# A change to a kernel

A Trainium2 kernel in raw Bass. Each change is traced through the code before it is run; then its result is given, and at the end why.

## The inputs

From the reference program:

~~~python
D_MODEL = 1024
BATCH = 1
SEQ = 256
DEPTH = 1
CONV_A_WIDTH = 512
CONV_A_K = 3
DN_HEADS = 8
DN_DK = 128
DN_DV = 128
DN_CONV_K = 5
CHUNK = 64
DN_QK = DN_HEADS * DN_DK
DN_VW = DN_HEADS * DN_DV
N_BRANCH = 2
D_FF = 2816
N_MOD = 9
EPS = 1e-6
SPLIT_SIZES = (
    CONV_A_WIDTH,
    CONV_A_WIDTH,
    CONV_A_WIDTH,
    2 * DN_QK + DN_VW,
    DN_VW,
    4 * DN_HEADS,
    N_BRANCH * D_MODEL,
)
IN_COLS = sum(SPLIT_SIZES)
SPLIT_OFFSETS = tuple(int(v) for v in np.cumsum(SPLIT_SIZES)[:-1])
DEPTH_2 = 2
N_MIXERS = 2
N_ATTN_LAYERS = (DEPTH_2 + 1) // 2
N_MLSTM_LAYERS = DEPTH_2 // 2
DA_HEADS = 8
DA_HEAD_DIM = 64
DA_V_DIM = 2 * DA_HEAD_DIM
DA_PROJ = 3 * DA_HEADS * 2 * DA_HEAD_DIM
Q_BLOCK = 128
REL_BUCKETS = 32
REL_MAX_DIST = 128
ML_HEADS = 4
ML_V_DIM = D_MODEL // ML_HEADS
ML_QK_DIM = ML_V_DIM // 2
ML_CHUNK = 64
CONV_WIDTH = 4
ML_QK_WIDTH = 2 * ML_HEADS * ML_QK_DIM
ML_V_WIDTH = ML_HEADS * ML_V_DIM
D_FF_2 = 4 * D_MODEL
_drawn_inputs = setup_inputs
def setup_inputs(seed=0):
    out = dict(first_inputs(seed))
    for name, value in second_inputs(seed + 1).items():
        if name != "x":
            out[name + "_2"] = value
    return out
def setup_inputs(seed=0):
    import zlib
    import numpy as np
    out = dict(_drawn_inputs(seed))
    spreads = {}
    factors = {'norm_ffn1': 4.169,
     'dn_norm': 8.0,
     'norm_ffn2': 7.014,
     'attn_lambda_q1_2': 8.0,
     'mlstm_norm_2': 2.844,
     'mlstm_b_i_2': 64.0,
     'mlstm_conv_b_2': 33.446,
     'mlstm_head_norm_2': 3.848}
    for name, (base, spread) in spreads.items():
        noise = np.random.default_rng([zlib.crc32(name.encode()), seed]).standard_normal(out[name].shape)
        drawn = base * np.exp(spread * noise) if base else spread * noise
        out[name] = __import__('jax').numpy.asarray(drawn.astype(out[name].dtype))
    for name, factor in factors.items():
        out[name] = (out[name] * factor).astype(out[name].dtype)
    return out
~~~

## The kernel

This version passes the check below. Parts that the changes do not touch are left out, as marked.

~~~python
from contextlib import ExitStack
import concourse.bass as bass
import numpy as np
from concourse import mybir
F32 = mybir.dt.float32
F32R = mybir.dt.float32r
ALU = mybir.AluOpType
ACT = mybir.ActivationFunctionType
AX = mybir.AxisListType
P = 128
S = 256
D = 1024
KD = D // P
FF = 2816
KF = FF // P
NMOD = 9
# ... lines 17 to 20 left out
HG = 4
NEG = -1e30
# ... lines 23 to 33 left out
B_ADA, CONV_A = 128, 200
# ... lines 35 to 37 left out
def constants():
# ... lines 39 to 43 left out
    low = (half == 0)
# ... lines 45 to 65 left out
def constants2():
# ... lines 67 to 78 left out
    after = np.where(k[None, :] >= q[:, None], 0.0, NEG)
# ... lines 80 to 90 left out
        self.engine, self.sem, self.n = engine, sem, 0
    def link(self, instruction):
        instruction.then_inc(self.sem, 1)
        self.n += 1
        self.engine.wait_ge(self.sem, self.n)
class Follow:
    def __init__(self, engine, sem):
        self.engine, self.sem, self.n = engine, sem, {}
    def next(self, name, steps=1):
        self.n[name] = self.n.get(name, 0) + steps
        self.engine.wait_ge(self.sem(name), self.n[name])
class Plan:
    def __init__(self):
        self.slab, self.slabs, self.loads, self.sums, self.key = {}, [], [], {}, []
        self.uses, self.due = [0, 0, 0, 0], []
        self.shared, self.seen = {}, {0: 0, 1: 0, 10: 0}
    def weight(self, key, w, k0, nk, col, wide=False):
# ... lines 108 to 112 left out
        self.due = []
# ... lines 114 to 117 left out
        elif key[0] in PAIRED:
# ... lines 119 to 132 left out
    def ada(self, p, late=True, halves=(0, 1)):
# ... lines 134 to 140 left out
    def bank(self, *key):
        return self.sums[key]
# ... lines 143 to 151 left out
    plan.ada(1, False, halves=(0,))
    plan.due = [("ada", 3)]
# ... lines 154 to 189 left out
    for kind, key in FIRST + FILL:
# ... lines 191 to 224 left out
    for kind, j in MSLABS:
# ... lines 226 to 232 left out
BY_VECTOR = (4, 5, 6, 7, 8, 17)
# ... lines 234 to 262 left out
def build(nc, A, out):
# ... lines 264 to 272 left out
    with ctx:
# ... lines 274 to 291 left out
        prm = sm("prm", [P, 3 * P])
        modc = sm("modc", [P, NMOD * KD])
# ... lines 294 to 312 left out
        def cs(name):
            a, n = C_at[name]
            return cst[:, a:a + n]
# ... lines 316 to 349 left out
        vns = at("vns", [P, HG, P], F32, dl + 32 * KB)
# ... lines 351 to 392 left out
        def row_at(p):
            return arow[4 if p == 13 else p % 2 + (2 if p in (14, 15) else 0)]
# ... lines 395 to 398 left out
        def bank(i):
            return ps[i][:, :]
# ... lines 401 to 403 left out
        def s(name):
            if name not in SEM:
                SEM[name] = ctx.enter_context(nc.semaphore(name))
            return SEM[name]
        raw_loaded = [s(f"raw_loaded{r}") for r in range(SLOTS)]
        bank_free = {b: s(f"bank_free{b}") for b in (0, 1, 5, 6, 10, 13)}
# ... lines 410 to 415 left out
        TB, TX, TAB, TE, TG, TGN, TBN, TGS, TEG, TED, TES = range(11)
# ... lines 417 to 436 left out
        def raw_half(n, h):
            w, k0, nk, col, wide = plan.slabs[n]
# ... lines 439 to 468 left out
        def _(sp):
            def load(i):
                kind, n = plan.loads[i]
                r = i % SLOTS
                if i >= SLOTS:
                    before, m = plan.loads[i - SLOTS]
                    if before == "ada":
                        p, a = divmod(m, 2)
                        if p in BY_VECTOR:
                            sp.wait_ge(s("row_sums"), 2 * BY_VECTOR.index(p) + a + 1)
# ... lines 479 to 489 left out
                w, k0, nk, col, wide = plan.slabs[n]
# ... lines 491 to 527 left out
        def _(pool):
            pool.memset(cpad, 0.0).then_inc(s("cpad_zero"), 1)
            for n in range(LAST + 1):
# ... lines 531 to 537 left out
                if plan.key[n][0] == "aqkv" and 4 <= AQKV.index(plan.key[n][1]) < 8:
# ... lines 539 to 541 left out
                    for k in (2 * c, 2 * c + 1):
                        g = prm[:, NRM["final"] + k:NRM["final"] + k + 1]
# ... lines 544 to 548 left out
        def _(pe):
            def open_bank(*key):
                b, before = plan.bank(*key)
                if before:
                    pe.wait_ge(bank_free[b], before)
                for other, n in plan.shared.get(key, ()):
                    pe.wait_ge(bank_free[other], n)
                return b
            def ada_sums(p, halves=(0, 1)):
                b = open_bank("ada", p) if 0 in halves else plan.bank("ada", p)[0]
                for a in halves:
                    r = arrived(pe, ("ada", 2 * p + a))
                    for k in range(4):
                        mm = pe.matmul(bank(b)[32 * k:32 * k + 32, :], cpad[:, 4 * a + k, :], raw4[r][:, k, :],
                                       start=(a == 0), stop=(a == 1), skip_group_check=True)
                    mm.then_inc(s("ada_sums"), 1)
            def mod_sums(p):
                if p in BY_VECTOR:
                    pe.wait_ge(s("row_sums"), 2 * BY_VECTOR.index(p) + 2)
                else:
                    b, before = plan.bank("ada", p)
# ... lines 570 to 577 stand in the diff
                i = (2 * n + h) % HALVES
                sem, count = low_ready(n, h)
                ks = range(0, 4) if wide else kparts(nk)[h]
                if h == 0:
                    pe.wait_ge(sem, count)
                by_tile = ready and ready[2] == 1
                for m, kt in [(m, kt) for kt in ks for m in range(2)] if by_tile else [(m, kt) for m in range(2) for kt in ks]:
# ... lines 585 to 592 left out
                    if b >= 10:
                        o = bank(b - 10 + m)
                        pe.matmul(two(b - 10 + m), x, z, start=(first and kt == ks.start), stop=False,
                                  skip_group_check=True)
                        mm = pe.matmul(o[:, 0:S], y, z[:, 0, :], start=False, stop=(last and kt == ks.stop - 1),
                                       skip_group_check=True)
                        continue
                    for q, (a, c) in enumerate(((x, 0), (x, 1), (y, 0))):
                        mm = pe.matmul(bank(b)[:, m * S:(m + 1) * S], a, z[c] if type(z) is tuple else z[:, c, :],
                                       start=(first and m == 0 and kt == ks.start and q == 0),
                                       stop=(last and kt == ks.stop - 1 and q == 2), skip_group_check=True)
# ... lines 604 to 620 left out
            def warm(n):
                for _ in range(n):
                    pe.matmul(bank(7), cs("ident"), cst[:, 0:512], start=True, stop=True, skip_group_check=True)
            def squares(norm, tiles=(0, 1, 6, 7)):
# ... lines 625 to 627 left out
                for k in (0, 1) if norm in LATE[:-1] else tiles:
# ... lines 629 to 631 left out
                    if norm == "final2":
                        for t in range(2):
                            mm = pe.matmul(bank(2)[:, t:t + 1], uf[:, k, t * P:(t + 1) * P], cs("ones")[:, 0:1],
                                           start=(k == 0 and t == 0), stop=last, skip_group_check=True)
                        continue
                    mm = pe.matmul(bank(2)[:, 0:S], cs("ones"), uf[:, k, :], start=(k == 0), stop=last,
                                   skip_group_check=True)
                    if norm == "attn":
                        mm = pe.matmul(bank(2)[:, S:2 * S], cs("ones"), sq2[0][:, k, :], start=False, stop=last,
                                       skip_group_check=True)
# ... lines 642 to 744 left out
            def mixer():
# ... lines 746 to 759 left out
                for b, key in ((5, ("ada", 13)), (6, ("mod", 13))):
                    pe.wait_ge(bank_free[b], plan.bank(*key)[1] + 1)
                for hh in range(2):
                    def fill(place):
                        for _ in range(FILLS[hh].get(place, 0)):
                            next(pieces)
# ... lines 766 to 768 left out
                follow.next("d_dp")
# ... lines 770 to 781 left out
            def gate_sums():
                pe.wait_ge(s("g_ready"), 1)
                pe.matmul(bank(4)[:, 0:16], cs("m01"), tk(TGN)[:, 0:16], start=True, stop=True)
                pe.matmul(bank(4)[:, 16:32], cs("m23"), tk(TGN)[:, 16:32], start=True, stop=True)
                for c, m in enumerate(("block", "lowones", "highones")):
                    mm = pe.matmul(bank(4)[:, 32 + 32 * c:64 + 32 * c], cs(m), tk(TGN), start=True, stop=True)
                mm.then_inc(s("g_ps"), 1)
            def spread(hh):
                pe.wait_ge(s("g_dp"), hh + 1)
                for j in range(2):
                    mm = pe.matmul(bank(2 + j), cs("block"), dec[:, 2 * j:2 * j + 2].rearrange("q n h c -> q (n h c)"),
                                   start=True, stop=True)
                mm.then_inc(s("g_pd"), 1)
# ... lines 795 to 802 stand in the diff
                        for side in range(2):
                            c = 3 - p if side else p
                            kc = chunk(qkv[:, HD + H[h], :], c)
                            o = (p * HG + h) * CH
# ... lines 807 to 809 left out
                mm.then_inc(s("d_pd"), 1)
                def turned(b, base):
                    for p in range(2):
                        for h in range(HG):
                            mm = pe.transpose(bank(b + p)[:, h * P:(h + 1) * P], pslice(qkv[:, base + H[h], :], p), idn)
# ... lines 815 to 820 stand in the diff
                    for h in range(HG):
                        o = 8 + p * HG + h
                        mm = pe.matmul(bank(2)[:, o:o + 1], pslice(sqq[:, h, :], p), cs("ones")[:, 0:1],
                                       start=True, stop=True)
                mm.then_inc(s("d_pa"), 1)
                fill("a1b")
                fill("a2")
                def over(rows, n):
                    return rows if n < 2 else SIDES[1 - SIDES.index(rows)]
                def pieces(b, left, right, into, out_of):
                    for q in range(2):
                        for h in range(HG):
                            for rows in SIDES:
                                for j in range(2):
# ... lines 835 to 839 left out
                                    if q == 1 and h == HG - 1 and rows == SIDES[1]:
                                        mm.then_inc(s("d_pa" if b == 4 else "d_pd"), 1)
                stay = lambda rows, n: rows
                unit = lambda rows, n, h: cs("ident")[rows, rows]
                follow.next("d_dp")
# ... lines 845 to 851 left out
                follow.next("d_dp")
                for j in range(2):
                    follow.next("d_ap")
                for level in range(5):
                    if level:
                        for j in range(2):
                            follow.next("d_dp")
                    pieces(4, bmat, unit, over, stay)
                    if not level:
                        follow.next("d_dp")
                    pieces(6, amat, lambda rows, n, h: bmat[rows, n, h, :], over, stay)
                    fill(f"p{level}")
                    for j in range(2):
                        follow.next("d_ap")
                        follow.next("d_dp")
                    pieces(2, tmat, lambda rows, n, h: pcs[rows, n, h, :], stay, over)
                    fill(f"l{level}")
                for j in range(2):
                    follow.next("d_dp")
                for n in range(4):
                    p = PAIR[n]
                    fill(f"s{n}a")
                    if n:
                        for b, base in ((2, HD), (3, 0)):
                            follow.next("d_dp")
# ... lines 877 to 883 left out
                            mm.then_inc(s("d_pd" if b == 2 else "d_pa"), 1)
                    fill(f"s{n}b")
                    follow.next("d_dp")
                    for h in range(HG):
                        for rows in SIDES:
                            mm = pe.matmul(bank(4)[rows, h * P:(h + 1) * P], bmat[rows, n, h, :], rr[rows, h, :],
# ... lines 890 to 897 stand in the diff
                                mm = pe.matmul(bank(6 + d)[:, h * P:(h + 1) * P], ktm[rows, p, h, :], vns[rows, h, :],
                                               start=True, stop=True)
                        mm.then_inc(s("d_pd"), 1)
                    follow.next("d_ap")
# ... lines 902 to 905 left out
                    mm.then_inc(s("d_pd"), 1)
# ... lines 907 to 910 left out
                for p in range(2):
                    follow.next("d_dp")
                    for h in range(HG):
                        mm = pe.transpose(bank(2 + p)[:, h * P:(h + 1) * P], oacc[:, p, h, :], idn)
                    mm.then_inc(s("d_pd"), 1)
            def attention():
                def evicted(j):
                    b, before = plan.bank("aqkv", j)
                    pe.wait_ge(bank_free[b], before + 1)
# ... lines 920 to 929 left out
                def values(g):
# ... lines 931 to 933 left out
                    for t in range(2):
                        for i in range(2):
                            mm = pe.transpose(bank(4)[:, (2 * t + i) * P:(2 * t + i + 1) * P],
                                              qa[:, 16 + 2 * g + i, t * P:(t + 1) * P], cs("ident"))
                    mm.then_inc(s("a_vT"), 1)
                def turned(h):
# ... lines 940 to 942 left out
                    for j, o in enumerate((256, 0, 128)):
                        mm = pe.transpose(bank(6)[:, j * P:(j + 1) * P], aa[h % 2][:, o:o + P], cs("ident"))
# ... lines 945 to 955 left out
                def out_turned(part):
                    pe.wait_ge(s("a_on"), part + 1)
                    for h in range(4):
                        for t in range(2):
                            mm = pe.transpose(bank(OUT_BANKS[part][h // 2])[:, (h % 2) * S + t * P:(h % 2) * S + (t + 1) * P],
                                              otm[:, t, 4 * part + h, :], cs("ident"))
                        if h % 2:
                            mm.then_inc(s("a_oT"), 1)
                def after(t):
# ... lines 965 to 1025 left out
            def mlstm():
# ... lines 1027 to 1033 left out
                def values(h):
                    b, before = plan.bank("mvo", h)
                    pe.wait_ge(bank_free[b], before + 1)
# ... lines 1037 to 1094 left out
                def after(t):
# ... lines 1096 to 1150 left out
        def _(act):
# ... lines 1152 to 1174 left out
            def row_out(p):
# ... lines 1176 to 1179 left out
                act.copy(row_at(p), bank(b)).then_inc(bank_free[b], 1)
# ... lines 1181 to 1195 left out
            def shifted(name):
                first = 8 * SPLIT.index(name)
                shift = {"ffn1": 0, "mix": 3, "ffn2": 6}[name]
                for k in range(KD):
# ... lines 1200 to 1202 left out
                    if name == "ffn1" and k % 4 == 0:
                        b, before = plan.bank("mod", k // 4)
                        act.wait_ge(bank_free[b], before + 1)
# ... lines 1206 to 1208 left out
            def fresh(name, key, c):
                b, before = plan.bank(*key)
                act.wait_ge(bank_free[b], before + 1)
# ... lines 1212 to 1224 left out
            def ffn(name, norm_name, then):
# ... lines 1226 to 1234 left out
                for i in range(11):
# ... lines 1236 to 1243 left out
                    act.wait_ge(bank_free[ba], before_a + 1)
# ... lines 1245 to 1257 left out
            def evict(key, dst, f=None):
# ... lines 1259 to 1261 left out
                op.then_inc(bank_free[b], 1)
# ... lines 1263 to 1308 left out
            def take(kind, key, after):
                if kind == "qkv":
                    hh, j = key
                    n = 6 * hh + j
                    if n >= 2:
                        act.wait_ge(s("conv_done"), n - 1)
                        act.wait_ge(s("silu_done"), n - 1)
                    b, _ = plan.bank(kind, key)
                    filled((kind, key))
                    act.copy(pad[n % 2][:, :, 2:2 + S], two(b))
                    k = CONV_DN + 48 + 8 * (j // 2) + HG * hh + 2 * (j % 2)
                    for m in range(2):
                        op = act.activation(cacc[n % 2][:, m, :], two(b)[:, m, :], ACT.Copy, scale=prm[:, k + m:k + m + 1])
                    op.then_inc(bank_free[b], 1)
                elif kind == "c":
                    evict((kind, key), yaf[:, 2 * key:2 * key + 2, :])
                elif kind == "b":
                    b, before = plan.bank(kind, key)
                    act.wait_ge(bank_free[b], before + 1)
                    sl = slice(2 * key, 2 * key + 2)
                    act.copy(ya_hl[:, sl, 0, :], yaf[:, sl, :]).then_inc(s("ya_hi_ready"), 1)
                elif kind == "z":
                    evict((kind, key), zs[key // 2][:, 2 * (key % 2):2 * (key % 2) + 2, :], ACT.Silu)
                elif kind == "ga":
                    act.wait_ge(s("ya_ready"), 2)
                    act.wait_ge(s("brow_out"), 16)
                    evict((kind, key), yao[key // 2][:, 2 * (key % 2):2 * (key % 2) + 2, :], ACT.Sigmoid)
                elif kind == "gb":
                    evict((kind, key), gb[key // 2][:, 2 * (key % 2):2 * (key % 2) + 2, :], ACT.Sigmoid)
                if after:
# ... lines 1339 to 1355 stand in the diff
                        split_hi(n + 1, 1)
                    if kind == "ya":
                        before = None
                    yield
                if before:
                    after = take(*before, after)
                if after:
                    silu(*after)
            def mixer():
# ... lines 1365 to 1368 left out
                for i in range(HEADSTART):
# ... lines 1370 to 1394 left out
                    if i == 7:
# ... lines 1396 to 1401 left out
                        act.activation(tk(TED), tk(TED), ACT.Exp).then_inc(s("eg_ready"), 1)
# ... lines 1403 to 1405 left out
                    def fill(place):
                        for _ in range(FILLS[hh].get(place, 0)):
                            next(pieces)
# ... lines 1409 to 1427 left out
            def delta(hh, fill):
                def b4(i):
# ... lines 1430 to 1433 left out
                for p in range(2):
                    follow.next("d_pa")
                    act.copy(ktm[:, p, :, :], b4(4 + p)).then_inc(s("d_ap"), 1)
# ... lines 1437 to 1442 left out
                fill("a2")
# ... lines 1444 to 1447 left out
                for p in range(2):
                    follow.next("d_pa")
                    op = act.copy(vtm[:, p, :, :], b4(2 + p))
# ... lines 1451 to 1457 left out
                for n in range(4):
                    fill(f"s{n}a")
                    if n:
                        follow.next("d_pa")
                        for h in range(HG):
                            e = tk(TEG).rearrange("q (n h) -> q n h", n=4)[:, n, hh * HG + h:hh * HG + h + 1]
# ... lines 1464 to 1470 stand in the diff
                    filled(("ga", 3))
                    heads_hi(0)
                fill("e0")
# ... lines 1474 to 1603 left out
            def mlstm():
# ... lines 1605 to 1634 left out
                def gate(h):
                    b, before = plan.bank("mvo", 4 + h)
                    act.wait_ge(bank_free[b], before + 1)
# ... lines 1638 to 1706 left out
        def _(dve):
            chain = Chain(dve, s("dve_order"))
            link = chain.link
            mul, add, sub = ALU.mult, ALU.add, ALU.subtract
# ... lines 1711 to 1721 left out
                    .then_inc(low_ready(n + 1, 0)[0], 1)
            def filled(key):
                dve.wait_ge(halves_done, 2 * plan.slab[key] + 2)
# ... lines 1725 to 1732 stand in the diff
                r = arrived(dve, ("ada", 2 * p + a))
                if a == 0:
                    dve.wait_ge(s("mod_sums"), turn(p) - 1)
                else:
                    dve.wait_ge(s("row_sums"), done)
                row = row_at(p)
                for k in range(4):
                    x, c = raw4[r][:, k, :], cpad[:, 4 * a + k, 0:1]
                    op = (dve.scalar_tensor_tensor(row, x, c, row, mul, add) if a or k else
# ... lines 1742 to 1750 left out
            def summed(name, c):
# ... lines 1752 to 1754 left out
                op = dve.tensor_tensor(uf[:, 0:2, :], uf[:, 0:2, :], uf[:, 2 * c:2 * c + 2, :], add)
                if name == "attn":
                    op = dve.tensor_tensor(sq2[0], sq2[0], sq2[c], add)
# ... lines 1758 to 1762 left out
            def gains(name):
                g = prm[:, NRM[name]:NRM[name] + KD]
                if name in MODS:
                    link(dve.scalar_tensor_tensor(gcol[:, 0:KD], mod_at(MODS[name] + 1), 1.0, g, add, mul))
# ... lines 1767 to 1771 left out
            def low(name, c):
# ... lines 1773 to 1779 left out
            def shifted_low(name, k):
                dve.wait_ge(s("u_hi_ready"), 8 * SPLIT.index(name) + k + 1)
                dve.scalar_tensor_tensor(u_lo[:, k, :], uf[:, k, :], mod_at(MODS[name])[:, k:k + 1],
                                         u_hi[:, k, :].bitcast(F32), add, sub).then_inc(s("u_ready"), 1)
# ... lines 1784 to 1798 left out
            def total(key, dst):
# ... lines 1800 to 1803 left out
                op.then_inc(bank_free[b], 1)
                dve.wait_ge(bank_free[b], before + 1)
            def residual(key, c, then, gate=None, factor=None):
# ... lines 1807 to 1825 left out
                op.then_inc(bank_free[b], 1)
                dve.wait_ge(bank_free[b], before + 1)
# ... lines 1828 to 1902 left out
            def take(kind, key, low):
                if low is not None:
                    ya_low(low)
                if kind == "ya":
                    ya_out(key, 1)
                    return None
                b, before = plan.bank(kind, key)
                if kind == "qkv":
                    hh, j = key
                    n = 6 * hh + j
                    dve.wait_ge(bank_free[b], before + 1)
                    if n >= 2:
                        dve.wait_ge(s("silu_done"), n - 1)
                    conv(n, 0)
                elif kind == "v":
                    bc, before_c = plan.bank("c", key)
                    dve.wait_ge(bank_free[bc], before_c + 1)
                    filled((kind, key))
                    sl = slice(2 * key, 2 * key + 2)
                    dve.tensor_tensor(cv[:, sl, 1:1 + S], yaf[:, sl, :], two(b), mul).then_inc(bank_free[b], 1)
                    dve.wait_ge(bank_free[b], before + 1)
                elif kind == "b":
                    filled((kind, key))
                    y = yaf[:, 2 * key:2 * key + 2, :]
                    dve.tensor_tensor(y, y, two(b), mul).then_inc(bank_free[b], 1)
                    return key
                return None
            def ya_out(j, h):
                b, before = plan.bank("ga", 2 * j + h)
                dve.wait_ge(bank_free[b], before + 1)
# ... lines 1933 to 1935 left out
                dve.tensor_tensor(y, y, two(b), mul).then_inc(bank_free[b], 1)
            def conv(n, m):
                k = 8 * (n % 6 // 2) + HG * (n // 6) + 2 * (n % 2) + m
                y = cacc[n % 2][:, m, :]
                for t in (0, 1, 3, 4):
                    w = prm[:, CONV_DN + 24 * t + k:CONV_DN + 24 * t + k + 1]
                    x = pad[n % 2][:, m, t:t + S]
                    op = dve.scalar_tensor_tensor(y, x, w, y, mul, add)
# ... lines 1944 to 1947 left out
            def conv_a(t):
                for m in range(4):
                    w = prm[:, CONV_A + 4 * t + m:CONV_A + 4 * t + m + 1]
                    x = cv[:, m, t:t + S]
                    op = (dve.tensor_scalar(yaf[:, m, :], x, w, None, mul) if t == 0 else
                          dve.scalar_tensor_tensor(yaf[:, m, :], x, w, yaf[:, m, :], mul, add))
                link(op)
            def ya_low(j):
                sl = slice(2 * j, 2 * j + 2)
                dve.wait_ge(s("ya_hi_ready"), j + 1)
                dve.tensor_tensor(ya_hl[:, sl, 1, :], yaf[:, sl, :], ya_hl[:, sl, 0, :].bitcast(F32), sub)\
                    .then_inc(s("ya_ready"), 1)
            def fill_pieces(items):
                before, low, due, rest = None, None, None, None
                for kind, key in items:
                    if kind in ("ada", "row", "mod"):
# ... lines 1964 to 1972 stand in the diff
                    elif low is not None:
                        ya_low(low)
                        low = None
# ... lines 1976 to 1981 left out
                    if rest is not None:
                        conv(rest, 1)
                        rest = None
                    if due is not None:
                        mod_out(due)
                        due = None
# ... lines 1988 to 1992 left out
                if before:
                    low = take(*before, low)
                    if before[0] == "qkv":
                        conv(6 * before[1][0] + before[1][1], 1)
            def mixer():
# ... lines 1998 to 2006 left out
                dve.tensor_reduce(lam[:, 0:2], lamv[:, 0:2, :], AX.X, add).then_inc(s("a_lam"), 1)
                pieces = fill_pieces(FIRST + FILL)
                for i in range(HEADSTART):
# ... lines 2010 to 2012 left out
                    if i == 4:
                        decay_rows(0)
                        dve.wait_ge(s("a_elam"), 1)
                        link(dve.tensor_tensor(lam[:, 4:5], lam[:, 3:4], lam[:, 2:3], sub))
                        link(dve.tensor_scalar(lam[:, 4:5], lam[:, 4:5], -LAMBDA_INIT, None, add))
                        link(dve.tensor_scalar(lam[:, 6:7], prm[:, SUBLN:SUBLN + 1], 1.0 - LAMBDA_INIT, None, mul))
                    if i == 7:
                        dve.wait_ge(s("gs_ready"), 1)
                        dve.wait_ge(s("eg_ready"), 1)
                        dve.tensor_tensor(tk(TED), bank(4)[:, 32:64], tk(TGS), sub).then_inc(s("dg_ready"), 1)
# ... lines 2023 to 2029 left out
                    def fill(place):
                        for _ in range(FILLS[hh].get(place, 0)):
                            next(pieces)
# ... lines 2033 to 2036 left out
                for j in range(4):
# ... lines 2038 to 2041 left out
                    dve.tensor_tensor(mt, gb[j // 2][:, sl, :], two(b), mul).then_inc(bank_free[b], 1)
                    dve.wait_ge(bank_free[b], before + 1)
                    x = yao[j // 2][:, sl, :]
                    dve.tensor_tensor(x, x, mt, add).then_inc(s("mg_f"), 1)
# ... lines 2046 to 2075 left out
            def wide(x, w):
                return x[:, :, None].broadcast_to([P, HG, w])
            def over(x, m):
                return x[:, None, :].broadcast_to([P, m, CH])
            def decay_rows(hh):
                dve.wait_ge(s("g_ready"), 1)
                for n in range(4):
                    op = dve.tensor_tensor(dec[:, n], wide(of(TGN, hh)[:, n], CH), over(cs("c01" if n < 2 else "c23"), HG), mul)
                op.then_inc(s("g_dp"), 1)
            def decay_logits(hh):
                dve.wait_ge(s("g_pd"), hh + 1)
                for n in range(4):
                    src = bank(2 + n // 2)[:, (n % 2) * S:(n % 2 + 1) * S].rearrange("q (h c) -> q h c", h=HG)
                    op = dve.tensor_tensor(dec[:, n], src, wide(of(TGS, hh)[:, n], CH), sub)
                link(op)
                for n in range(4):
                    op = dve.tensor_tensor(dec[:, n], dec[:, n], over(cs("neg01" if n < 2 else "neg23"), HG), add)
# ... lines 2093 to 2098 left out
            def delta(hh, fill):
                hs = slice(hh * HG, hh * HG + HG)
                t4 = lambda r: of(r, hh)
                flat = lambda x: x.rearrange("q n h c -> q (n h) c")
                ssk, rk = tk(TX)[:, 16:24], tk(TX)[:, 24:32]
                follow.next("d_pd")
                own = flat(tmpc)[:, 0:2 * HG]
                link(dve.tensor_tensor(own, bank(6).rearrange("q (m c) -> q m c", c=CH), over(cs("identc"), 2 * HG), mul))
                link(dve.tensor_reduce(ssk, own, AX.X, add))
                dve.tensor_scalar(ssk, ssk, EPS, None, add).then_inc(s("ssk_ready"), 1)
# ... lines 2109 to 2111 left out
                dve.tensor_tensor(t4(TRK)[:, 0:2], t4(TBN)[:, 0:2], r2, mul)
                dve.tensor_tensor(t4(TRK)[:, 2], t4(TBN)[:, 2], r2[:, 1], mul)
                link(dve.tensor_tensor(t4(TRK)[:, 3], t4(TBN)[:, 3], r2[:, 0], mul))
                dve.wait_ge(s("g_ad"), hh + 1)
                for n in range(4):
                    op = dve.tensor_tensor(decb[:, n], dec[:, n], wide(t4(TRK)[:, n], CH), mul)
# ... lines 2118 to 2122 left out
                link(op)
                dve.memset(cc[:, 3:4], 0.0).then_inc(s("d_dp"), 1)
                lv = cs("levels").rearrange("q (l c) -> q l c", l=6)
                link(dve.tensor_tensor(flat(tmpc), flat(pcs), over(lv[:, 0], 4 * HG), mul))
# ... lines 2127 to 2138 stand in the diff
                link(dve.reciprocal(rs[:, 8:16], rs[:, 8:16]))
                link(dve.tensor_scalar(rs[:, 8:16], rs[:, 8:16], float(P) ** -0.5, None, mul))
                link(dve.tensor_tensor(tk(TX)[:, 8:16], rs[:, 8:16], rs[:, 8:16], mul))
                fill("a5")
                for level in range(5):
                    mask = lv[:, level + 1:level + 2, :].broadcast_to([P, 2 * HG, CH])
                    for j in range(2):
                        follow.next("d_pd")
                        dve.tensor_tensor(flat(pcs[:, 2 * j:2 * j + 2]), bank(6 + j).rearrange("q (m c) -> q m c", c=CH),
                                          mask, mul).then_inc(s("d_dp"), 1)
                    fill(f"p{level}")
                    for j in range(2):
                        follow.next("d_pd")
                        x = flat(bmat[:, 2 * j:2 * j + 2])
                        dve.tensor_tensor(x, x, bank(2 + j).rearrange("q (m c) -> q m c", c=CH), sub)\
                            .then_inc(s("d_dp"), 1)
                    if level == 4:
                        follow.next("d_ad")
                        dve.tensor_tensor(rr, vtm[:, PAIR[0]], wide(nk[:, PAIR[0]], P), mul).then_inc(s("d_dp"), 1)
                    fill(f"l{level}")
                def squared(p):
                    link(dve.tensor_tensor(osq[:, p], oacc[:, p], oacc[:, p], mul))
                    link(dve.tensor_reduce(tk(TX, 8)[:, HG * p:HG * p + HG], osq[:, p], AX.X, add))
                for n in range(4):
                    p = PAIR[n]
                    fill(f"s{n}a")
                    if n:
                        link(dve.tensor_tensor(t1, vtm[:, p], wide(nk[:, p], P), mul))
                        follow.next("d_pd")
                        for h in range(HG):
                            op = dve.scalar_tensor_tensor(rr[:, h, :], bank(2)[:, h * P:(h + 1) * P],
                                                          t4(TAB)[:, n, h:h + 1], t1[:, h, :], mul, add)
                        op.then_inc(s("d_dp"), 1)
# ... lines 2172 to 2187 stand in the diff
                            op = (dve.tensor_tensor(st[:, d], st[:, d], bd, add) if n else dve.tensor_copy(st[:, d], bd))
                        op.then_inc(s("d_dp"), 1)
                    if n:
                        follow.next("d_ad")
                        if n >= 2:
                            link(dve.tensor_tensor(t3, t3, oacc[:, p], add))
                    follow.next("d_pd")
                    b5 = bank(5).rearrange("q (h c) -> q h c", h=HG)
                    op = dve.tensor_tensor(oacc[:, p], t3, b5, add) if n else dve.tensor_copy(oacc[:, p], b5)
                    if n < 3:
                        op.then_inc(s("d_dp"), 1)
                    else:
                        link(op)
                squared(0)
# ... lines 2202 to 2209 stand in the diff
                fill("e")
                follow.next("d_ad")
                link(dve.reciprocal(tk(TE, 8), tk(TE, 8)))
                link(dve.tensor_tensor(tk(TE, 8), tk(TE, 8), tk(TE)[:, 8:16], mul))
                for p in range(2):
                    dve.tensor_tensor(oacc[:, p], oacc[:, p], wide(tk(TE, 8)[:, HG * p:HG * p + HG], P), mul)\
                        .then_inc(s("d_dp"), 1)
                for j in (2 * hh, 2 * hh + 1):
                    b, before = plan.bank("z", j)
                    dve.wait_ge(bank_free[b], before + 1)
                for p in range(2):
                    follow.next("d_pd")
                    for h in range(HG):
                        t = hh * HG + h
                        op = dve.scalar_tensor_tensor(pair(qkv[:, t, :], p),
                                                      bank(2 + p)[:, h * P:(h + 1) * P].rearrange("q (c t) -> q c t", c=2),
                                                      prm[:, DN_NORM:DN_NORM + 1], pair(zs[hh][:, h, :], p), mul, mul)
                op.then_inc(s("d_dp"), 1)
                if hh == 1:
                    dve.memset(cc[:, 3:4], 0.0).then_inc(s("d_da"), 1)
            def mlp(name, norm_name, then):
# ... lines 2231 to 2235 left out
                for j in range(16):
# ... lines 2237 to 2244 left out
                    if j == 1:
                        dve.wait_ge(s("ss_ready"), NORMS.index(norm_name) + 1)
                        link(dve.tensor_scalar(rms, bank(2)[:, 0:S], 1.0 / D, EPS, mul, add))
                        link(dve.reciprocal(rstd, rms))
                mid_low(15)
                for g in range(4):
                    for q in range(4):
                        ahead(plan.slab[(name + "d", g, q)])
                        if q == 1 and g and then in SPLIT:
                            low(then, g - 1)
# ... lines 2255 to 2258 left out
                if then in SPLIT:
                    low(then, 3)
            def columns(name, n, then):
                for j in range(n):
                    ahead(plan.slab[(name, j)])
                    if j:
                        low(then, j - 1)
# ... lines 2266 to 2268 left out
                low(then, n - 1)
            def evict(key, dst, r):
                b, _ = plan.bank(*key)
                filled(key)
                return dve.tensor_tensor(dst, two(b), r[:, None, :].broadcast_to([P, 2, S]), mul).then_inc(bank_free[b], 1)
            def attention():
# ... lines 2275 to 2278 left out
                dve.scalar_tensor_tensor(mt[:, 0, :], rms, EPS * D, bank(2)[:, S:2 * S], mul, add).then_inc(s("second_ss"), 1)
                dve.wait_ge(s("rms2_ready"), 1)
                link(dve.reciprocal(sil[:, 1, :], mt[:, 1, :]))
                def take(j):
                    evict(("aqkv", j), qa[:, 2 * j:2 * j + 2, :], sil[:, 1, :])
                def scores(h):
# ... lines 2285 to 2294 left out
                    dve.tensor_reduce(c[:, :, 1:2], x[:, :, 0:256], AX.X, ALU.max, negate=True).then_inc(s("a_max"), 1)
# ... lines 2296 to 2381 left out
            def mlstm():
                IG, X, T, LF, AR, CM, NCM, EM, ONE = range(9)
                row = lambda k: rows2[0:4, k, :]
                def take(i):
                    kind, j = MSLABS[i]
                    if kind == "mqk":
                        evict((kind, j), pad2[MSILU.index(j) % 2][:, :, 3:3 + S], rstd)
                    else:
                        evict((kind, j), vo[:, 2 * j:2 * j + 2, :], rstd)
                def conv2(e):
                    b, before = plan.bank("mqk", MSILU[e])
                    dve.wait_ge(bank_free[b], before + 1)
# ... lines 2394 to 2404 left out
                def logits():
# ... lines 2406 to 2411 left out
                    dve.scalar_tensor_tensor(row(T), row(X), -1.0, row(X), mul, ALU.max).then_inc(s("m_x"), 1)
                def scans():
# ... lines 2414 to 2419 left out
                    dve.tensor_tensor(row(EM), row(X), row(CM), add).then_inc(s("m_m"), 1)
                def spread(h):
                    rowp, x = bank(2)[:, (h % 2) * S:(h % 2 + 1) * S], ex2[h % 2]
                    dve.wait_ge(s("m_row"), h // 2 + 1)
                    dve.tensor_tensor(x[:, 0:S], rowp, cs2("after"), add)
                    dve.tensor_tensor(x[:, S:S + P], rowp[:, P:S], cs2("after")[:, 0:P], add).then_inc(s("m_d"), 1)
# ... lines 2426 to 2432 left out
                def squared(g):
# ... lines 2434 to 2445 left out
                    dve.scalar_tensor_tensor(root2[:, sl], ss2[:, sl], 1.0 / 256, dsq2[:, sl], mul, add).then_inc(s("m_r2"), 1)
# ... lines 2447 to 2558 left out
~~~

## The check

Each version is built for the chip and then run in the instruction-level simulator with its race detector on. The run must end, and the outputs must be finite and agree with the reference within bounds. A version can fail by a data race, a semaphore race, a deadlock, NaN or inf, wrong values, a read of memory that it has not written, or a refusal by the build. The simulator fills memory that was never written with NaN and refuses most reads of bytes that still belong to an earlier tile. The race detector takes semaphore waits and drains, with what follows from them, as order. Queue order serves between TensorE's matmuls and transposes, except in the row-tile case below; on another engine it does not order a compute instruction's write after an earlier compute instruction's read, whatever the distance. It also counts as data races, when nothing orders them, two engines on one PSUM bank and 32-partition quadrant, reads included; two matmuls from different row tiles of one tiling mode into one bank and quadrant; and two Pool instructions in which different Q7 cores both read or both write the same 16 partitions, the cores being counted from each operand's start partition. A wait on an engine's compute instruction covers its earlier compute instructions. Most reads of SBUF or PSUM bytes last written under another tensor's name are refused, padding included.

## Change 1, to the kernel above

~~~diff
--- before.py
+++ after.py
@@ -570,8 +570,11 @@
                     pe.wait_ge(bank_free[b], before + 1)
                 b = open_bank("mod", p)
                 for q in range(4):
-                    mm = pe.matmul(bank(b)[:, q:q + 1], row_at(p)[:, q * P:(q + 1) * P], cs("ones")[:, 0:1],
-                                   start=True, stop=True, skip_group_check=True)
+                    x = row_at(p)[:, q * P:(q + 1) * P]
+                    if p in BY_VECTOR:
+                        mm = pe.matmul(bank(b)[:, q:q + 1], x, cs("ones")[:, 0:1], start=True, stop=True, skip_group_check=True)
+                    else:
+                        mm = pe.transpose(bank(b)[:, q * P:(q + 1) * P], x, cs("ident"))
                 mm.then_inc(s("mod_sums"), 1)
             def half(n, h, b, hl, first, last, ready=None, between={}):
                 w, k0, nk, col, wide = plan.slabs[n]
@@ -795,8 +798,6 @@
             def delta(hh, fill):
                 H = [hh * HG + h for h in range(HG)]
                 idn = cs("ident")
-                if hh:
-                    follow.next("d_dp")
                 pe.wait_ge(s("silu_done"), 4 + 6 * hh)
                 for p in range(2):
                     for h in range(HG):
@@ -815,6 +816,8 @@
                         mm.then_inc(s("d_pa"), 1)
                 turned(4, HD)
                 fill("a1")
+                if hh:
+                    follow.next("d_dp")
                 follow.next("d_ap")
                 pe.wait_ge(s("g_da"), hh + 1)
                 for p in range(2):
@@ -890,8 +893,8 @@
                                            start=True, stop=True)
                     mm.then_inc(s("d_pd"), 1)
                     fill(f"s{n}c")
-                    follow.next("d_dp")
                     if n < 3:
+                        follow.next("d_dp")
                         for h in range(HG):
                             for d in range(2):
                                 rows = SIDES[side_of(n, d)]
@@ -1339,17 +1342,21 @@
                     silu(*after)
                 return key if kind == "qkv" else None
             def fill_pieces(items):
-                before, after = None, None
+                before, after, crowded = None, None, False
                 for kind, key in items:
                     if kind in ("ada", "row", "mod"):
                         if kind == "row":
                             row_out(key)
+                        crowded = crowded or kind == "ada"
                         continue
                     n = plan.slab[(kind, key)]
+                    if before and crowded:
+                        after = take(*before, after)
                     if (kind, key) != FIRST[0]:
                         split_hi(n + 1, 0)
-                    if before:
+                    if before and not crowded:
                         after = take(*before, after)
+                    crowded = False
                     before = (kind, key)
                     yield
                     if (kind, key) != FIRST[0]:
@@ -1464,7 +1471,10 @@
                             op = act.activation(t3[:, h, :], bank(3)[:, h * P:(h + 1) * P], ACT.Copy, scale=e)
                         op.then_inc(s("d_ad"), 1)
                     fill(f"s{n}b")
-                    follow.next("d_dp", (25 + 3 * hh, 4, 4, 4)[n])
+                    if n < 3:
+                        follow.next("d_dp", (25 + 6 * hh, 4, 4)[n])
+                    else:
+                        follow.next("d_pd", 34 + 3 * hh)
                     act.copy(vn, b4(4)).then_inc(s("d_ap"), 1)
                     fill(f"s{n}c")
                 if hh:
@@ -1725,8 +1735,11 @@
             def mod_out(p):
                 b, before = plan.bank("mod", p)
                 dve.wait_ge(s("mod_sums"), turn(p) + 1)
-                dve.tensor_tensor(modc[:, 4 * p:4 * p + 4], bank(b)[:, 0:4], prm[:, B_ADA + 4 * p:B_ADA + 4 * p + 4], add)\
-                    .then_inc(bank_free[b], 1)
+                m, x = modc[:, 4 * p:4 * p + 4], bank(b)[:, 0:4]
+                if p not in BY_VECTOR:
+                    link(dve.tensor_reduce(m, bank(b).rearrange("q (c r e) -> q c r e", c=4, r=4)[:, :, :, 0], AX.X, add))
+                    x = m
+                dve.tensor_tensor(m, x, prm[:, B_ADA + 4 * p:B_ADA + 4 * p + 4], add).then_inc(bank_free[b], 1)
                 dve.wait_ge(bank_free[b], before + 1)
             def rows(p, a):
                 done = 2 * BY_VECTOR.index(p) + a
@@ -1964,9 +1977,15 @@
                         if kind == "mod":
                             due = key
                         continue
+                    early = due is not None and before and before[0] == "b"
+                    if early:
+                        prior, low = low, take(*before, None)
                     if (kind, key) != FIRST[0]:
                         ahead(plan.slab[(kind, key)])
-                    if before:
+                    if early:
+                        if prior is not None:
+                            ya_low(prior)
+                    elif before:
                         low = take(*before, low)
                         if before[0] == "qkv":
                             rest = 6 * before[1][0] + before[1][1]
@@ -2127,12 +2146,12 @@
                 dve.tensor_tensor(flat(bmat), over(cs("identc"), 4 * HG), flat(tmpc), sub).then_inc(s("d_dp"), 1)
                 fill("a1")
                 fill("a1b")
+                fill("a2")
                 for n in range(4):
                     op = dve.tensor_tensor(attm[:, n], by_pair(7, n), decb[:, n], mul)
                 op.then_inc(s("d_dp"), 1)
                 dve.tensor_tensor(t4(TED), t4(TED), t4(TRK), mul)
                 link(dve.tensor_scalar(t4(TAB), t4(TEG), -1.0, None, mul))
-                fill("a2")
                 follow.next("d_ad")
                 rs = tk(TE, 16)
                 nk = rs[:, 0:8].rearrange("q (p h) -> q p h", p=2)
@@ -2172,16 +2191,20 @@
                     fill(f"s{n}b")
                     if n == 3:
                         squared(1)
-                    follow.next("d_pd")
-                    b4 = bank(4).rearrange("q (h c) -> q h c", h=HG)
-                    dve.tensor_tensor(vns, b4, wide(t4(TED)[:, n], P), mul).then_inc(s("d_dp"), 1)
-                    fill(f"s{n}c")
-                    if n < 3:
+                        if hh == 0:
+                            decay_rows(1)
+                        follow.next("d_pd")
+                    else:
+                        follow.next("d_pd")
+                        b4 = bank(4).rearrange("q (h c) -> q h c", h=HG)
+                        dve.tensor_tensor(vns, b4, wide(t4(TED)[:, n], P), mul).then_inc(s("d_dp"), 1)
                         if n:
                             for d in range(2):
                                 es = tok[:, TES + side_of(n, d), :].rearrange("q (n h) -> q n h", n=4)[:, n, hs]
                                 op = dve.tensor_tensor(st[:, d], st[:, d], wide(es, P), mul)
                             link(op)
+                    fill(f"s{n}c")
+                    if n < 3:
                         follow.next("d_pd")
                         for d in range(2):
                             bd = bank(6 + d).rearrange("q (h c) -> q h c", h=HG)
@@ -2202,8 +2225,6 @@
                 dve.tensor_tensor(tk(TX, 8), tk(TX, 8), tk(TX)[:, 8:16], mul).then_inc(s("d_da"), 1)
                 if hh:
                     heads_low(0)
-                else:
-                    decay_rows(1)
                 fill("e0")
                 if hh == 0:
                     decay_logits(1)
~~~

### Trace

1. Hunks in order, with what each touches.
 - PE `mod_sums`: for p outside `BY_VECTOR`, four transposes fill all 512 columns of the mod bank; before, four ones-matmuls filled columns 0 to 3.
 - PE `delta`: the hh=1 opening `follow.next("d_dp")` moves behind `turned(4, HD)` and `fill("a1")`. Banks 6, 7, 4, 5.
 - PE: the `d_dp` wait before the bank 6/7 products applies only for n<3.
 - ACT `fill_pieces`: with `crowded`, `take(*before, after)` precedes `split_hi(n + 1, 0)`.
 - ACT `delta`: new `d_dp` counts; n=3 waits on `d_pd`.
 - DVE `mod_out`: reduce, then add, into `modc`.
 - DVE `fill_pieces`: an early `take` for kind "b" when `due` is set.
 - DVE `delta`: `fill("a2")` moves before `attm`.
 - DVE state loop: `vns` is dropped at n=3, the decay of `st` moves before `fill(s{n}c)`, and `decay_rows(1)` moves up to n=3.

2. Mod values. `ada_sums` writes rows 32k to 32k+31 from the 32 columns of `cpad[:, 4 * a + k, :]`, so all 128 rows of the bank are written, and `act.copy(row_at(p), bank(b))` copies them all. `cpad` is memset to 0.0 and its column 0 is the one DVE reads as the coefficient, so row 32k carries the sum. Transposing block q puts row r in column 128q+r. The view `(c r e)` with c=4, r=4, e=32 by inference, index 0, picks 128c+32r. Reducing over r gives [128,4], the shape of `modc[:, 4 * p:4 * p + 4]`. The value equals the old column sum, since the other rows are zero.

3. Legality there. The transpose reads SBUF and writes fp32 PSUM; nothing accumulates in the bank. The reduce has one PSUM input, and the add then has two SBUF inputs that both start at partition 0. `link(...)` makes DVE wait before the in-place add. The increment of `bank_free[b]` sits on the add, after the linked reduce, so PE cannot reopen the bank before the read. Could another tenant of the bank lose data to the wider write? `open_bank("mod", p)` waits for the previous tenant in the plan and its shared banks, so among the plan's groups the bank is held whole. The load of `ident` is in a left-out part; `warm` already uses it on PE.

4. DVE `d_dp` increments per half. Opening: the `cc` memset 1, `bmat` 2, `attm` 3. Levels: 5 x 4 gives 23, plus `rr` gives 24. n=0: `vns` 25, `st` 26, `oacc` 27. n=1: 28 to 31. n=2: 32 to 35. n=3: `rr` 36, formerly `vns` 37. Two `oacc` scalings and the final product then end at 40 before, 39 now. The old ACT constants check this: 25, 29, 33, 37, then 37+28=65=40+25. So no left-out increment disturbs the count.

5. New ACT counts. hh=0: 25, 29, 33. hh=1: 33+31=64=39+25, then 68 and 72. Each is exactly the `vns` increment, so ACT reads bank 4 only after DVE has.

6. `d_pd` on PE: first products 1; levels 4 each (`pieces(6, ...)` and `pieces(2, ...)`, two increments apiece) gives 21. n=0: 22, 23, 24. n=1: 25 to 28. n=2: 29 to 32. n=3: bank 2 at 33, bank 4 at 34, the output at 35, transposes 36 and 37. ACT waits 34, which is the bank 4 product. For hh=1, 34+37=71=37+34. This is right unless a left-out ACT line also follows `d_pd`; no printed ACT line does. At n=3 DVE no longer reads bank 4, so ACT is its only reader. The older `vn` read by PE (increment 32) lies before 34.

7. PE `d_dp` side. At n=3 its waits are 34, 35 (the two before banks 2 and 3) and 36. The output product into bank 5 follows 35, which is DVE's `oacc` read of n=2. The final transposes wait 37 and 38, the two scalings. The moved wait takes 39, and line 769 takes 78 after hh=1. All agree.

8. Does hh=1 now overwrite banks still being read? Before the moved wait PE has 38 and the n=3 `d_ap`. Banks 6 and 7 were last read by the state add of n=2 (34). Bank 4 was last read by ACT's `vn` copy, covered by `d_ap`. Bank 5 was last read by the n=3 `oacc`, before 37. The pending DVE final product reads banks 2 and 3; the first later write there, `bank(2)[:, o:o + 1]`, stands after the moved wait. That product writes `qkv` tiles 0 to 3, while hh=1 reads tiles 4 to 7 and HD+4 onward. An early `d_pd` 38 cannot falsely satisfy 36 or 37, because PE increments in order.

9. `decay_rows(1)` raises `g_dp` to 2 earlier. Formerly DVE had passed its n=3 `d_ad` wait by then, which covered ACT's read of bank 3. Can `spread(1)` now overwrite bank 3 too soon? In the old order `g_dp`=2 needed PE's output increment 35, so `spread(1)` must stand after that point in PE's program or the old kernel would have hung. PE's `follow.next("d_ap")` precedes 35 and waits on ACT's `vn` copy, which follows the bank 3 activations. DVE's bank 2 read is 36. The order holds. `dec` of half 0 was last read for `decb`, with many links since. Whether `dec` shares bytes with `osq` or `t3` stands in left-out allocation lines.

10. Moved `st` decay, n=1: PE reads `st` for banks 2 and 3 before the bank 4 product whose increment 26 DVE has waited for. The previous `st` add precedes the link of `t1`. `link(op)` precedes the later add. At n=3 neither `vns` nor `st` is used by PE.

11. `fill("a2")` before `attm`: could PE's a2 pieces need `attm`? PE reaches its next `d_dp` only after `fill("a2")`, and three waits (line 844, the one after it, level 0) collect 1, 2, 3. Bank 7 is rewritten only after 3. `TED` is covered by the link of `TAB`.

12. ACT `crowded`. Taking first means waiting for slab n-1 on PE, whose halves are already split. The dangerous kind is "b": ACT waits `bank_free[b]` from DVE's multiply, while DVE's `ahead` may wait for ACT's `split_hi(n + 1, 0)`. The early branch breaks that ring when `due` is set: DVE multiplies, then calls `ahead`. ACT keys on "ada", DVE on "mod"; whether both share each gap after a "b" is decided by left-out schedule lines.

13. Other kinds under `crowded`. For "qkv", ACT waits for the convolution of n-2, completed in DVE's earlier piece, so no ring forms. "c", "z" and "gb" wait only on PE in the printed lines. "ga" waits for `ya_ready` 2; its distance from "b" is also unprinted. In the early branch `ya_low(prior)` waits on ACT's take of an earlier piece, and `low` carries the new key onward.

14. Weighing. Every printed count balances in both halves, each advanced PSUM write has a covering wait, and the new reduction reproduces the sums. The unresolved points are the ada/mod pairing at "b", with a deadlock as its form, and unseen aliasing of `dec`. The riskiest new access is PE's early write of banks 4 and 5 in hh=1, closed by the n=3 `follow.next("d_ap")` and the two `d_dp` waits before the transposes. The forecast is a pass.

Verdict before the run: it passes the check (chance of passing: 77 in 100).

### Result

The version passed the check. It also gave the right result on a Trainium2 chip.

## Why change 1 passed

A near version failed with a data race:

~~~text
PsumBankConflict: PSUM bank conflict (core 0): DVE READ(ps4) and the earlier Activation READ(ps4) both use PSUM bank 4, partitions 0-31, and nothing orders them: the earlier instruction is Activation instruction #309 and engine DVE is only synchronized with Activation instructions through #306.
Prior Instruction I-14381 : ACT TensorCopy wait:S[d_pd]>=22 out=[dt.float32@vn_122_set:[[512, 128], [1, 512]]] in=[dt.float32@ps4_set:[[512, 128], [1, 512]]]  update:S[d_ap]++1
[cut]
~~~

From that version to this one:

~~~diff
--- before.py
+++ after.py
@@ -1472,5 +1472,8 @@
                         op.then_inc(s("d_ad"), 1)
                     fill(f"s{n}b")
-                    follow.next("d_pd", (22 + 3 * hh, 4, 4, 4)[n])
+                    if n < 3:
+                        follow.next("d_dp", (25 + 6 * hh, 4, 4)[n])
+                    else:
+                        follow.next("d_pd", 34 + 3 * hh)
                     act.copy(vn, b4(4)).then_inc(s("d_ap"), 1)
                     fill(f"s{n}c")
~~~

The easiest place to break is PSUM bank 4, which both ACT and DVE read after the same PE product. DVE reads it in `dve.tensor_tensor(vns, b4, ...)` at n<3, and ACT reads it in `act.copy(vn, b4(4))`.

The near version made ACT wait `follow.next("d_pd", (22 + 3 * hh, 4, 4, 4)[n])`. At n=0 in the first half that is `d_pd`>=22, the bank 4 product, which is also what DVE waits for. Nothing then ordered the two reads. The message names ACT's `vn` copy (I-14381, `S[d_pd]>=22`) and a DVE read of ps4, likely the `vns` multiply. The check's statement counts two engines on one bank and quadrant as a race, reads included, and the Trainium skill's PSUM page reports read against read colliding on trn2.

The passing line is `follow.next("d_dp", (25 + 6 * hh, 4, 4)[n])`. Per half `d_dp` runs 1 `cc`, 2 `bmat`, 3 `attm`, 23 after five levels, 24 `rr`, 25 `vns`. ACT therefore waits for `vns` at 25, 29, 33, and in the second half at 64, 68, 72 (39 + 25, then steps of 4).

At n=3 DVE computes no `vns`, so ACT is bank 4's only reader. There `follow.next("d_pd", 34 + 3 * hh)` waits 34, then 71, just the bank 4 product.

The trace in hindsight. The forecast was right. Steps 4 to 6 decided it: ACT's counts 25, 29, 33 and 64, 68, 72 are the `vns` increments, and 34 and 71 are the n=3 bank 4 products. All recount correctly.

Step 10 is likely false in "At n=3 neither `vns` nor `st` is used by PE". The same step has PE read `st` for banks 2 and 3, and those products are under `if n:`, which includes n=3. The reading lines are left out. What the code does show is that DVE writes no `st` at n=3, so the conclusion stands.

Steps 9 and 12 left doubts on unprinted lines: aliasing of `dec`, and the "ada"/"mod" pairing after "b". The run shows no race and no deadlock from them; the pairing itself remains unprinted.

To carry over. When a change moves a wait on a copy out of a PSUM bank that another engine also reads, check that the new count is reached only after the other reader has finished, or that the other reader waits for this copy, for each trip; if both wait for the common producer alone, the two reads are left unordered.
